# A change to a kernel

A Trainium2 kernel in raw Bass. Each change is traced through the code before it is run; then its result is given, and at the end why.

## The inputs

From the reference program:

~~~python
D_MODEL = 1024
BATCH = 1
SEQ = 512
DEPTH = 1
MEM_LEN = 256
D_MIX = D_MODEL
CONV_CH = D_MIX // 2
CONV_WIDTH = 31
DA_HEADS = 4
DA_HEAD_DIM = 64
DA_V_DIM = 2 * DA_HEAD_DIM
DA_WIDTH = DA_HEADS * DA_V_DIM
QK_COLS = DA_HEADS * 2 * DA_HEAD_DIM
IN_COLS = 2 * CONV_CH + 2 * QK_COLS + DA_WIDTH
X_HEADS = 4
X_HEAD_DIM = D_MODEL // X_HEADS
D_FF = 2816
ROPE_THETA = 10000.0
Q_BLOCK = 128
NORM_EPS = 1e-6
NEG_INF = -1e30
kernel_name = "hybrid_conformer_diffattn_macaron_block"
_drawn_inputs = setup_inputs
def setup_inputs(seed: int = 0) -> dict:
    key = jax.random.key(seed)
    ks = jax.random.split(key, 32)
    f32 = jnp.float32
    def w(k, shape, fan_in):
        return jax.random.normal(k, shape, f32) * (fan_in ** -0.5)
    def gain(k, shape):
        return 1.0 + 0.01 * jax.random.normal(k, shape, f32)
    def small(k, shape, s=0.01):
        return s * jax.random.normal(k, shape, f32)
    L = DEPTH
    x = jax.random.normal(ks[0], (BATCH, SEQ, D_MODEL), f32)
    mem = jax.random.normal(ks[1], (BATCH, MEM_LEN, D_MODEL), f32)
    offsets = jax.random.randint(ks[2], (BATCH, 1), 0, 1024, dtype=jnp.int32)
    positions = (offsets + jnp.arange(SEQ, dtype=jnp.int32)[None, :]).astype(jnp.int32)
    return {
        "x": x,
        "mem": mem,
        "positions": positions,
        "ffn1_norm": gain(ks[3], (L, D_MODEL)),
        "ffn1_w_gu": w(ks[4], (L, D_MODEL, 2 * D_FF), D_MODEL),
        "ffn1_w_down": w(ks[5], (L, D_FF, D_MODEL), D_FF),
        "mix_norm": gain(ks[6], (L, D_MODEL)),
        "w_in": w(ks[7], (L, D_MODEL, IN_COLS), D_MODEL),
        "conv_w": w(ks[8], (L, CONV_WIDTH, CONV_CH), CONV_WIDTH),
        "conv_b": small(ks[9], (L, CONV_CH)),
        "conv_ln_g": gain(ks[10], (L, CONV_CH)),
        "conv_ln_b": small(ks[11], (L, CONV_CH)),
        "lambda_q1": small(ks[12], (L, DA_HEAD_DIM), 0.1),
        "lambda_k1": small(ks[13], (L, DA_HEAD_DIM), 0.1),
        "lambda_q2": small(ks[14], (L, DA_HEAD_DIM), 0.1),
        "lambda_k2": small(ks[15], (L, DA_HEAD_DIM), 0.1),
        "da_norm_g": gain(ks[16], (L, DA_V_DIM)),
        "w_out": w(ks[17], (L, D_MIX, D_MODEL), D_MIX),
        "xattn_norm": gain(ks[18], (L, D_MODEL)),
        "mem_norm": gain(ks[19], (L, D_MODEL)),
        "w_xq": w(ks[20], (L, D_MODEL, D_MODEL), D_MODEL),
        "w_xkv": w(ks[21], (L, D_MODEL, 2 * D_MODEL), D_MODEL),
        "w_xo": w(ks[22], (L, D_MODEL, D_MODEL), D_MODEL),
        "ffn2_norm": gain(ks[23], (L, D_MODEL)),
        "ffn2_w_gu": w(ks[24], (L, D_MODEL, 2 * D_FF), D_MODEL),
        "ffn2_w_down": w(ks[25], (L, D_FF, D_MODEL), D_FF),
        "final_norm": gain(ks[26], (D_MODEL,)),
    }
def setup_inputs(seed=0):
    import zlib
    import numpy as np
    out = dict(_drawn_inputs(seed))
    spreads = {}
    factors = {'ffn1_norm': 8.0,
     'mix_norm': 6.052,
     'conv_b': 39.782,
     'conv_ln_g': 200.0,
     'conv_ln_b': 200.0,
     'lambda_q2': 116.898,
     'da_norm_g': 200.0,
     'xattn_norm': 30.037,
     'mem_norm': 27.585,
     'ffn2_norm': 199.33,
     'final_norm': 177.047}
    for name, (base, spread) in spreads.items():
        noise = np.random.default_rng([zlib.crc32(name.encode()), seed]).standard_normal(out[name].shape)
        drawn = base * np.exp(spread * noise) if base else spread * noise
        out[name] = __import__('jax').numpy.asarray(drawn.astype(out[name].dtype))
    for name, factor in factors.items():
        out[name] = (out[name] * factor).astype(out[name].dtype)
    return out
~~~

## The kernel

This version passes the check below. Parts that the changes do not touch are left out, as marked.

~~~python
import math
from contextlib import ExitStack
import numpy as np
import concourse.bass as bass
from concourse import mybir
ALU = mybir.AluOpType
ACT = mybir.ActivationFunctionType
AX = mybir.AxisListType
F32 = mybir.dt.float32
F32R = mybir.dt.float32r
I32 = mybir.dt.int32
P = 128
T = 512
D = 1024
DC = D // P
FF = 2816
FC = FF // P
M = 256
MT = M // P
TT = T // P
CONV = 512
CC = CONV // P
TAPS = 31
PAD = TAPS - 1
HEADS = 4
HD = 64
# ... lines 27 to 33 left out
Q0, K0, V0 = 2 * CONV, 2 * CONV + 512, 2 * CONV + 1024
N_GU, N_DOWN = FC, 12
GU1, DOWN1 = 0, FC
# ... lines 37 to 42 stand in the diff
XQ = WO + 4
XO = XQ + 4
GU2 = XO + 4
DOWN2 = GU2 + FC
# ... lines 47 to 50 left out
C_BIAS, LN_G, LN_B, DA_G = 48, 52, 56, 60
# ... lines 52 to 61 left out
def hybrid_layer(nc, x, mem, positions, ffn1_norm, ffn1_w_gu, ffn1_w_down, mix_norm, w_in, conv_w,
# ... lines 63 to 66 left out
    with ExitStack() as ctx:
        def at(name, offset, shape, dt=F32):
            return nc.alloc_sbuf_tensor_at(name, shape, dt, offset=base + offset)
        def sem(name):
            return ctx.enter_context(nc.semaphore(name))
        KB = 1024
# ... lines 73 to 76 left out
        A, R = 64 * KB, 96 * KB
        S = 192 * KB
# ... lines 79 to 89 left out
        conv = at("conv", R + 52 * KB + 256, [P, CC, T])
        ln_r = at("ln_r", R + 60 * KB + 256, [P, T])
# ... lines 92 to 94 left out
        mem_rows = at("mem_rows", R + 88 * KB, [P, MT, D])
# ... lines 96 to 99 left out
        xp_hi, xp_lo = at("xp_hi", A, [P, XH, MT, T], F32R), at("xp_lo", A + 16 * KB, [P, XH, MT, T], F32R)
        y_T, y_rows = at("y_T", A, [P, DC, T]), at("y_rows", A + 16 * KB, [P, TT, D])
        r_bc = at("r_bc", S, [P, T])
        ss = at("ss", S + 2 * KB, [P, T])
        sq = at("sq", S + 4 * KB, [P, T])
        hf = at("hf", S + 6 * KB, [P, 2, T])
        ident = at("ident", S + 10 * KB, [P, P])
        ones = at("ones", S + 10 * KB + 512, [P, P])
        par = at("par", S + 11 * KB + 512, [P, 64])
        cw = at("cw", S + 12 * KB, [P, 128])
        small = at("small", S + 12 * KB + 512, [P, 128])
        ang_c, ang_s = at("ang_c", S + 13 * KB, [P, T]), at("ang_s", S + 15 * KB, [P, T])
        cmask = at("cmask", S + 15 * KB, [P, T])
        pr = at("pr", S + 17 * KB, [P, 2, T])
        aT_hi, aT_lo = at("aT_hi", S + 21 * KB, [P, 2, T], F32R), at("aT_lo", S + 25 * KB, [P, 2, T], F32R)
        u_hi = [at(f"u_hi{c}", o, [P, T], F32R) for c, o in enumerate(
            (R + 48 * KB, R + 50 * KB, S + 13 * KB, R + 60 * KB + 256))]
        u_lo = at("u_lo", R + 52 * KB + 256, [P, CC, T], F32R)
        par_rows, cw_rows = at("par_rows", S + 21 * KB, [P, P]), at("cw_rows", S + 21 * KB + 512, [P, P])
        pos_i, pos_f = at("pos_i", S + 22 * KB, [1, T], I32), at("pos_f", S + 24 * KB, [1, T])
        lam_in, lam_pr = at("lam_in", S + 26 * KB, [HD, 4]), at("lam_pr", S + 26 * KB + 64, [HD, 2])
        eps, inv_freq, rope_sign = small[:, 0:1], small[:, 1:2], small[:, 2:3]
# ... lines 122 to 128 left out
        o_rows = hf[:, 0, :]
        proj = ctx.enter_context(nc.psum_tensor("proj", [P, 4, T], F32))
# ... lines 131 to 133 left out
        w_landed = [sem(f"w_landed{b}") for b in range(2)]
        w_hi_done, w_lo_done, w_used = sem("w_hi_done"), sem("w_lo_done"), sem("w_used")
        par_landed, x_landed, mem_landed = sem("par_landed"), [sem(f"x_landed{t}") for t in range(TT)], sem("mem_landed")
        consts_set, ident_set, par_turned, par_set = sem("consts_set"), sem("ident_set"), sem("par_turned"), sem("par_set")
        pos_ready, pos_bc, ang_ready, rope_step, rope_ready = (sem("pos_ready"), sem("pos_bc"), sem("ang_ready"),
                                                               sem("rope_step"), sem("rope_ready"))
        lam_prod, lam_sums, lam_exped, lam_set = sem("lam_prod"), sem("lam_sums"), sem("lam_exped"), sem("lam_set")
        x_turned, hT_ready, xg_hi_done, xg_lo_done = sem("x_turned"), sem("hT_ready"), sem("xg_hi_done"), sem("xg_lo_done")
        sq_done, tail_sq, ss_done, stat_done, std_done, r_done = (sem("sq_done"), sem("tail_sq"), sem("ss_done"), sem("stat_done"),
                                                         sem("std_done"), sem("r_done"))
        col_stat, col_std, col_r = sem("col_stat"), sem("col_std"), sem("col_r")
        gate_sum, gate_scaled, up_scaled, silu_done = sem("gate_sum"), sem("gate_scaled"), sem("up_scaled"), sem("silu_done")
        hidden_done, h_hi_done, h_lo_done = sem("hidden_done"), sem("h_hi_done"), sem("h_lo_done")
        raw_evac, gate_r, value_r, sig_done, u_done = (sem("raw_evac"), sem("gate_r"), sem("value_r"),
                                                       sem("sig_done"), sem("u_done"))
        pad_set, conv_step, conv_done = sem("pad_set"), sem("conv_step"), sem("conv_done")
        trig_done, table_done = sem("trig_done"), sem("table_done")
# ... lines 151 to 157 stand in the diff
                                                                sem("mkv_hi_done"), sem("mkv_lo_done"))
        scores_done, cmask_set, max_done, exp_done = sem("scores_done"), sem("cmask_set"), sem("max_done"), sem("exp_done")
        sum_rd, ratio_set, attn_done, a_turned = sem("sum_rd"), sem("ratio_set"), sem("attn_done"), sem("a_turned")
        aT_hi_done, aT_lo_done, pv_done = sem("aT_hi_done"), sem("aT_lo_done"), sem("pv_done")
        o_copied, o_sq, o_std, o_rd, o_scaled, o_turned, o_hi_done, o_lo_done = (
            sem("o_copied"), sem("o_sq"), sem("o_std"), sem("o_rd"), sem("o_scaled"), sem("o_turned"),
            sem("o_hi_done"), sem("o_lo_done"))
        ln_mean, ln_centered, ln_sq, ln_acc, ln_var, ln_std, ln_rd, ln_scaled, ln_silu, ln_hi, ln_lo = (
            sem("ln_mean"), sem("ln_centered"), sem("ln_sq"), sem("ln_acc"), sem("ln_var"), sem("ln_std"),
            sem("ln_rd"), sem("ln_scaled"), sem("ln_silu"), sem("ln_hi"), sem("ln_lo"))
        xq_scaled, xq_hi_done, xq_lo_done = sem("xq_scaled"), sem("xq_hi_done"), sem("xq_lo_done")
        xs_done, x_max, x_exp, x_rd, x_norm, x_turn, xp_hi_done, xp_lo_done = (
            sem("xs_done"), sem("x_max"), sem("x_exp"), sem("x_rd"), sem("x_norm"),
            sem("x_turn"), sem("xp_hi_done"), sem("xp_lo_done"))
        xpv_done, xo_hi_done, xo_lo_done = sem("xpv_done"), sem("xo_hi_done"), sem("xo_lo_done")
        y_turned, y_copied_act, y_copied_dve, y_scaled, y_stored = (
            sem("y_turned"), sem("y_copied_act"), sem("y_copied_dve"), sem("y_scaled"), sem("y_stored"))
# ... lines 175 to 190 left out
        def _(sp):
            def load(b, halves, wait=None):
                if wait is not None:
                    sp.wait_ge(w_lo_done, wait)
                for dst, src in halves:
                    sp.dma_start(dst, src).then_inc(w_landed[b], 16)
# ... lines 197 to 214 left out
            for t in range(TT):
                sp.dma_start(x_rows[:, t, :], x[0, t * P:(t + 1) * P, :]).then_inc(x_landed[t], 16)
            for b in range(2):
                load(b, gu_halves(0, b, b))
            with sp.Fori(1, FC // 2) as i:
                for b in range(2):
                    load(b, gu_halves(0, i * 2 + b, b), GU1 + i * 2 + b - 1)
            with sp.Fori(0, 2) as i:
                for q in range(2):
                    for g in range(3):
                        load((3 * q + g) % 2, down_halves(0, i * 2 + q, g, (3 * q + g) % 2),
                             DOWN1 + i * 6 + 3 * q + g - 1)
# ... lines 227 to 235 stand in the diff
                load(t % 2, square_halves(xkv_view, t * 256, t % 2), MK + t - 1)
            for t in range(4):
                load(t % 2, broad_halves(xkv_view, 4 * (t % 2), D + 512 * (t // 2), t % 2), MV + t - 1)
            for first, view in ((WO, out_view), (XQ, xq_view), (XO, xo_view)):
                for t in range(4):
                    load(t % 2, square_halves(view, t * 256, t % 2), first + t - 1)
            with sp.Fori(0, FC // 2) as i:
                for b in range(2):
                    load(b, gu_halves(1, i * 2 + b, b), GU2 + i * 2 + b - 1)
            with sp.Fori(0, 2) as i:
# ... lines 246 to 249 left out
            for t in range(TT):
                sp.wait_ge(y_scaled, t + 1)
                sp.dma_start(out[0, t * P:(t + 1) * P, :], y_rows[:, t, :]).then_inc(y_stored, 16)
            sp.wait_ge(y_stored, 16 * TT)
        @block.scalar
        def _(act):
            def split_hi(n, b):
                act.activation(w_hi[b][:, :], w_raw[b][:, :], ACT.Copy).then_inc(w_hi_done, 1)
            def next_hi(n, b):
                act.wait_ge(w_used, n + 1)
                act.wait_ge(w_landed[b], n * 16 + (64 - 16 * b))
                split_hi(n + 2, b)
            def std_of_tokens(phase, d):
                act.wait_ge(stat_done, phase + 1)
                act.activation(r_bc[:, :], stat[:, :], ACT.Sqrt, bias=eps, scale=1.0 / d).then_inc(std_done, 1)
            def tail_squares(done):
                act.wait_ge(hT_ready, done + DC)
                for j in range(2):
                    act.activation(hf[:, j, :], hT[:, DC - 2 + j, :], ACT.Square).then_inc(tail_sq, 1)
# ... lines 269 to 284 left out
            for c in range(DC):
# ... lines 286 to 290 left out
                act.activation(xa_hi[:, c, :], hT[:, c, :], ACT.Copy,
                               scale=par[:, G_FFN1 + c:G_FFN1 + c + 1]).then_inc(xg_hi_done, 1)
            tail_squares(0)
            def gate_up(i, b, f, tile):
# ... lines 295 to 297 left out
                act.wait_ge(hidden_done, c + 1)
                act.activation(h_hi[:, bass.ds(2 * i + b, 1), :], hf[:, b:b + 1, :], ACT.Copy).then_inc(h_hi_done, 1)
                next_hi(n, b)
            def ffn(f, tile):
# ... lines 302 to 304 left out
                with act.Fori(1, FC // 2) as i:
                    for b in range(2):
                        gate_up(i, b, f, tile)
            def residual_hi(hi, done, gain, chunk):
                act.wait_ge(hT_ready, done + chunk + 1)
# ... lines 310 to 315 stand in the diff
                        if g == 2:
                            for j in range(2):
                                residual_hi(xa_hi, 8, G_MIX, i * 4 + 2 * q + j)
                        next_hi(DOWN1 + i * 6 + 3 * q + g, (3 * q + g) % 2)
            act.wait_ge(h_lo_done, FC)
# ... lines 321 to 324 left out
            act.wait_ge(up_scaled, FC)
            std_of_tokens(1, D)
            act.wait_ge(col_stat, 1)
            act.activation(r_col, turn[:, 0:TT], ACT.Sqrt, bias=eps, scale=1.0 / D).then_inc(col_std, 1)
            def raw_copy(dst, m, j, scale=1.0):
                act.activation(dst, proj[:, 2 * (m % 2) + j, :], ACT.Copy, scale=scale).then_inc(raw_evac, 1)
# ... lines 331 to 333 left out
            def memory_norm():
                act.wait_ge(mem_landed, 16)
# ... lines 336 to 341 left out
                act.activation(mem_r, mem_ss, ACT.Sqrt, bias=eps, scale=1.0 / D).then_inc(mem_std, 1)
            def memory_scale():
                act.wait_ge(mem_rd, 1)
                for t in range(MT):
                    act.activation(mem_rows[:, t, :], mem_rows[:, t, :], ACT.Copy,
                                   scale=mem_r[:, t:t + 1]).then_inc(mem_scaled, 1)
            for m, (kind, c) in enumerate(MIX_ORDER):
                act.wait_ge(w_used, MIX + m + 1)
                if kind == "c":
                    if c >= 2:
                        act.wait_ge(u_done, c - 1)
# ... lines 353 to 375 left out
            def memT_high(c):
                bank, o = (score[:, c // 2, :] if c < 4 else proj[:, c // 2 - 2, :]), (c % 2) * M
                act.wait_ge(mem_turned, c // 2 + 1)
                act.activation(memT_hi[:, c, :], bank[:, o:o + M], ACT.Copy,
                               scale=par[:, G_MEM + c:G_MEM + c + 1]).then_inc(memT_hi_done, 1)
# ... lines 381 to 393 stand in the diff
                for a in range(2):
                    act.wait_ge(max_done, 2 * s + a + 1)
# ... lines 396 to 398 left out
                    act.activation(probs(s, a)[:, 0:w], score_bank(s)[:, a, 0:w], ACT.Exp, bias=neg_max[:, k:k + 1],
                                   scale=-1.0, accum_out=row_sum[:, k:k + 1]).then_inc(exp_done, 1)
# ... lines 401 to 406 left out
            def mem_high(t):
                if t < 4:
                    act.wait_ge(w_used, MK + t + 1)
                    act.activation(mk_hi[:, 2 * t:2 * t + 2, :].rearrange("p j m -> p (j m)"), proj[:, t % 2, :],
                                   ACT.Copy).then_inc(mkv_hi_done, 1)
                elif t % 2:
                    act.wait_ge(w_used, MK + t + 1)
                    half = (t - 4) // 2
                    act.activation(mv_hi[:, :, 512 * half:512 * half + 512], proj[:, 0:2, :],
                                   ACT.Copy).then_inc(mkv_hi_done, 1)
            def o_outputs(h):
                act.wait_ge(pv_done, 4 * h + 4)
                if h >= 1:
                    act.wait_ge(o_turned, h)
                for i in range(TT):
# ... lines 422 to 427 stand in the diff
                        act.wait_ge(o_sq, 4 * h + i)
                    act.activation(sq[:, 0:P], o_rows[:, i * P:(i + 1) * P], ACT.Square,
                                   accum_out=o_ss[:, i:i + 1]).then_inc(o_sq, 1)
                act.wait_ge(o_sq, 4 * h + 4)
                act.activation(o_ss, o_ss, ACT.Sqrt, bias=eps, scale=1.0 / P).then_inc(o_std, 1)
            def o_high(h):
# ... lines 434 to 452 stand in the diff
                        act.activation(conv[:, c, :], conv[:, c, :], ACT.Silu, bias=par[:, LN_B + c:LN_B + c + 1],
                                       scale=par[:, LN_G + c:LN_G + c + 1]).then_inc(ln_silu, 1)
                if s == 10:
# ... lines 456 to 465 stand in the diff
                    for j in range(2):
                        residual_hi(hi, done, gain, 2 * t + j)
                    if t == 3:
                        tail_squares(done)
                    next_hi(first + t, t % 2)
            out_tiles(WO, xb_hi, 16, G_XATTN)
            act.wait_ge(value_r, CC)
# ... lines 473 to 476 left out
            def x_exps(s):
                for j in range(2):
# ... lines 479 to 482 left out
                    act.activation(pr[:, s % 2, j * M:(j + 1) * M], score[:, s % 2, j * M:(j + 1) * M], ACT.Exp,
                                   bias=neg_max[:, k:k + 1], accum_out=row_sum[:, k:k + 1]).then_inc(x_exp, 1)
# ... lines 485 to 512 left out
            for pair in range(4):
                for g in range(3):
                    if g == 2:
                        for j in range(2):
                            c = 2 * pair + j
                            act.wait_ge(hT_ready, 32 + c + 1)
                            act.activation(y_T[:, c, :], hT[:, c, :], ACT.Copy,
                                           scale=par[:, G_FINAL + c:G_FINAL + c + 1]).then_inc(xg_hi_done, 1)
# ... lines 521 to 531 left out
        def _(pool):
# ... lines 533 to 585 left out
            for m, (kind, c) in enumerate(MIX_ORDER):
                b = c % 2
                next_lo(MIX + m, m % 2)
                if kind == "c":
                    pool.wait_ge(raw_evac, 2 * m + 2)
                    pool.wait_ge(r_done, 2)
                    pool.tensor_tensor(c_raw[:, b, 0, :], c_raw[:, b, 0, :], r_bc[:, :], ALU.mult).then_inc(gate_r, 1)
                    pool.tensor_tensor(c_raw[:, b, 1, :], c_raw[:, b, 1, :], r_bc[:, :], ALU.mult).then_inc(value_r, 1)
                    pool.wait_ge(value_r, c + 1)
                    pool.wait_ge(sig_done, c + 1)
                    if c >= 2:
                        pool.wait_ge(conv_done, c - 1)
                    pool.tensor_tensor(u_pad[b][:, PAD:PAD + T], c_raw[:, b, 1, :], c_raw[:, b, 0, :],
                                       ALU.mult).then_inc(u_done, 1)
                else:
                    pool.wait_ge(swapped[b], 64 * (c // 2 + 1))
                    pool.wait_ge(table_done, 2)
                    for j in range(2):
                        pool.tensor_tensor(q_swap[:, b, j, :], q_swap[:, b, j, :], ang_s[:, :],
                                           ALU.mult).then_inc(q_sin, 1)
                    for j in range(2):
                        pool.wait_ge(q_sin, 2 * c + j + 1)
                        pool.wait_ge(q_cos, 2 * c + j + 1)
                        pool.tensor_tensor(q_raw[:, b, j, :], q_raw[:, b, j, :], q_swap[:, b, j, :],
                                           ALU.add).then_inc(q_rot, 1)
            pool.wait_ge(q_sin, 2 * HEADS)
            pool.memset(cmask[:, :], 0.0).then_inc(cmask_set, 1)
            pool.wait_ge(cmask_set, 1)
            pool.affine_select(out=cmask[:, T - P:], in_=cmask[:, T - P:], compare_op=ALU.is_ge, fill=NEG, base=0,
                               pattern=[[-1, P]], channel_multiplier=1).then_inc(cmask_set, 1)
            next_lo(VT, 0)
# ... lines 617 to 623 stand in the diff
                            pool.tensor_tensor(ss[:, :], conv[:, 0, :], conv[:, 0, :], ALU.mult).then_inc(ln_acc, 1)
                        else:
                            pool.wait_ge(ln_acc, c)
# ... lines 627 to 633 stand in the diff
            def out_tiles(first, phase):
                for t in range(4):
                    next_lo(first + t, t % 2)
                    for c in (2 * t, 2 * t + 1):
                        if c < DC - 2:
# ... lines 639 to 648 left out
        def _(dve):
# ... lines 650 to 658 left out
            def low_of_gained(lo, hi, done, gain, chunk):
                dve.wait_ge(xg_hi_done, done + chunk + 1)
                dve.scalar_tensor_tensor(out=lo[:, bass.ds(chunk, 1), :], in0=hT[:, bass.ds(chunk, 1), :],
                                         scalar=par[:, bass.ds(gain + chunk, 1)],
                                         in1=hi[:, bass.ds(chunk, 1), :].bitcast(F32),
                                         op0=ALU.mult, op1=ALU.subtract).then_inc(xg_lo_done, 1)
# ... lines 665 to 703 left out
            def residual(q, j, chunk, factor):
                dve.scalar_tensor_tensor(out=hT[:, bass.ds(chunk, 1), :], in0=proj[:, 2 * q + j:2 * q + j + 1, :],
                                         scalar=factor, in1=hT[:, bass.ds(chunk, 1), :],
                                         op0=ALU.mult, op1=ALU.add).then_inc(hT_ready, 1)
            ffn(0, GU1)
            dve.wait_ge(lam_exped, 1)
            with dve.Fori(0, 2) as i:
                for q in range(2):
                    for g in range(3):
                        n = DOWN1 + i * 6 + 3 * q + g
                        if g == 2:
                            dve.wait_ge(w_used, n + 1)
# ... lines 716 to 720 left out
            dve.scalar_tensor_tensor(out=neg_lam, in0=lam_exp[:, 1:2], scalar=-LAMBDA_INIT, in1=lam_exp[:, 0:1],
                                     op0=ALU.add, op1=ALU.subtract).then_inc(lam_set, 1)
            dve.tensor_scalar(da_gain, par[:, DA_G:DA_G + 1], 1.0 - LAMBDA_INIT, None, ALU.mult).then_inc(lam_set, 1)
# ... lines 724 to 726 left out
            dve.wait_ge(r_done, 2)
            dve.wait_ge(trig_done, 2)
            dve.tensor_tensor(ang_c[:, :], ang_c[:, :], r_bc[:, :], ALU.mult).then_inc(table_done, 1)
# ... lines 730 to 745 stand in the diff
                for j in range(2):
                    dve.wait_ge(swapped[h % 2], 64 * (h // 2 + 1))
                    dve.tensor_tensor(q_raw[:, h % 2, j, :], q_raw[:, h % 2, j, :], ang_c[:, :],
                                      ALU.mult).then_inc(q_cos, 1)
            def low_qk(h):
                dve.wait_ge(qk_hi_done, h + 1)
                dve.tensor_tensor(qk_lo[:, h, :, :], q_raw[:, h % 2, :, :], qk_hi[:, h, :, :].bitcast(F32),
                                  ALU.subtract).then_inc(qk_lo_done, 1)
            def memory_inverse():
                dve.wait_ge(mem_std, 1)
# ... lines 756 to 766 stand in the diff
                dve.scalar_tensor_tensor(out=memT_lo[:, c, :], in0=bank[:, o:o + M],
# ... lines 768 to 780 stand in the diff
                    k = 2 * (s % 2) + a
                    dve.wait_ge(scores_done, 2 * s + a + 1)
                    bank = score_bank(s)[:, a, 0:w]
                    dve.tensor_tensor_reduce(bank, bank, cmask[:, T - w:], -1.0, -NEG, ALU.add, ALU.min,
                                             accum_out=neg_max[:, k:k + 1]).then_inc(max_done, 1)
            def combine(s):
                w, k, n = (s % 4 + 1) * P, 2 * (s % 2), 2 * (s % 8)
                dve.wait_ge(exp_done, 2 * s + 2)
                dve.reciprocal(inverse[:, n:n + 2], row_sum[:, k:k + 2]).then_inc(sum_rd, 1)
                dve.wait_ge(sum_rd, s + 1)
                dve.tensor_scalar(ratio[:, s % 2:s % 2 + 1], inverse[:, n + 1:n + 2], neg_lam, row_sum[:, k:k + 1],
                                  ALU.mult, ALU.mult).then_inc(ratio_set, 1)
                dve.wait_ge(ratio_set, s + 1)
                dve.scalar_tensor_tensor(out=probs(s, 0)[:, 0:w], in0=probs(s, 1)[:, 0:w], scalar=ratio[:, s % 2:s % 2 + 1],
                                         in1=probs(s, 0)[:, 0:w], op0=ALU.mult, op1=ALU.add).then_inc(attn_done, 1)
            def aT_low(s):
                w = (s % 4 + 1) * P
                dve.wait_ge(aT_hi_done, s + 1)
                dve.tensor_tensor(aT_lo[:, s % 2, 0:w], turn[:, 0:w], aT_hi[:, s % 2, 0:w].bitcast(F32),
                                  ALU.subtract).then_inc(aT_lo_done, 1)
            def mem_low(t):
                if t < 4:
                    dve.wait_ge(mkv_hi_done, t + 1)
                    dve.tensor_tensor(mk_lo[:, 2 * t:2 * t + 2, :].rearrange("p j m -> p (j m)"), proj[:, t % 2, :],
                                      mk_hi[:, 2 * t:2 * t + 2, :].rearrange("p j m -> p (j m)").bitcast(F32),
                                      ALU.subtract).then_inc(mkv_lo_done, 1)
                elif t % 2:
                    half = (t - 4) // 2
                    dve.wait_ge(mkv_hi_done, 4 + half + 1)
                    dve.tensor_tensor(mv_lo[:, :, 512 * half:512 * half + 512], proj[:, 0:2, :],
                                      mv_hi[:, :, 512 * half:512 * half + 512].bitcast(F32),
                                      ALU.subtract).then_inc(mkv_lo_done, 1)
            def o_norm(h):
                dve.wait_ge(o_std, h + 1)
                dve.reciprocal(o_r, o_ss).then_inc(o_rd, 1)
                dve.wait_ge(o_rd, h + 1)
                for i in range(TT):
                    dve.tensor_scalar(o_rows[:, i * P:(i + 1) * P], o_rows[:, i * P:(i + 1) * P], o_r[:, i:i + 1],
                                      None, ALU.mult).then_inc(o_scaled, 1)
            def o_low(h):
                dve.wait_ge(o_hi_done, h + 1)
                dve.scalar_tensor_tensor(out=xa_lo[:, 4 + h, :], in0=turn[:, :], scalar=da_gain,
                                         in1=xa_hi[:, 4 + h, :].bitcast(F32), op0=ALU.mult,
                                         op1=ALU.subtract).then_inc(o_lo_done, 1)
# ... lines 825 to 848 stand in the diff
                    for c in range(CC):
# ... lines 850 to 857 stand in the diff
            o_low(HEADS - 1)
            def out_tiles(first, hi, lo, done, gain):
                for t in range(4):
                    dve.wait_ge(w_used, first + t + 1)
# ... lines 862 to 867 left out
            def xq_low(h):
                dve.wait_ge(w_used, XQ + h + 1)
# ... lines 870 to 872 left out
                for j in range(2):
                    dve.scalar_tensor_tensor(out=hf[:, j, :], in0=proj[:, 2 * (h % 2) + j, :], scalar=XSCALE,
                                             in1=r_bc[:, :], op0=ALU.mult, op1=ALU.mult).then_inc(xq_scaled, 1)
# ... lines 876 to 939 left out
        def _(pe):
# ... lines 941 to 978 left out
            def gate_up(i, b, f, tile, first=None):
# ... lines 980 to 984 left out
                for j in range(2):
                    for k in range(DC):
                        if first is not None and b == 0 and j == 0:
                            pe.wait_ge(xg_lo_done, first + k + 1)
                        last = product(proj[:, 2 * b + j, :], cols(b, k, j), (xa_hi[:, k, :], xa_lo[:, k, :]),
                                       k == 0, k == DC - 1)
                    last.then_inc(w_used if j else gate_sum, 1)
            def ffn(f, tile, first, down):
# ... lines 993 to 998 left out
                with pe.Fori(0, 2) as i:
                    for q in range(2):
                        for g, (f0, f1) in enumerate(GROUPS):
                            b = (3 * q + g) % 2
                            pe.wait_ge(w_lo_done, down + i * 6 + 3 * q + g + 1)
                            pe.wait_ge(h_lo_done, FC * f + f1)
                            if g == 0:
                                pe.wait_ge(up_scaled, FC * (f + 1))
                                pe.wait_ge(hT_ready, first + 8 + i * 4 + 2 * q - 2)
                            for j in range(2):
                                for k in range(f0, f1):
                                    last = product(proj[:, 2 * q + j, :], cols(b, k - f0, j, f1 - f0),
                                                   (h_hi[:, k, :], h_lo[:, k, :]), k == 0, k == FC - 1)
                            last.then_inc(w_used, 1)
            pe.wait_ge(hT_ready, DC)
            ffn(0, GU1, 0, DOWN1)
            def turn_memory(first):
                if first == 0:
                    pe.wait_ge(mem_scaled, MT)
# ... lines 1018 to 1024 stand in the diff
                        o = (c % 2) * M + t * P
                        last = pe.transpose(bank[:, o:o + P], mem_rows[:, t, c * P:(c + 1) * P], ident[:, :])
                    if c % 2:
                        last.then_inc(mem_turned, 1)
            def column_pair(n, m, x, ready=None):
                pe.wait_ge(w_lo_done, n + 1)
                for j in range(2):
                    for k in range(DC):
                        if ready is not None and j == 0:
                            ready(k)
                        last = product(proj[:, 2 * (m % 2) + j, :], cols(n % 2, k, j), x(k), k == 0, k == DC - 1)
                last.then_inc(w_used, 1)
# ... lines 1037 to 1045 left out
                    column_stats(turn, 1)
                if m == 6:
                    turn_memory(0)
# ... lines 1049 to 1060 stand in the diff
                w = (i + 1) * P
                pe.wait_ge(qk_lo_done, h + 1)
                if s >= 2:
                    pe.wait_ge(exp_done, 2 * (s - 1))
# ... lines 1065 to 1071 stand in the diff
                    k = [t[half, h, 1, 0:w] for t in (qk_hi, qk_lo)]
                    product(score_bank(s)[:, a, 0:w], q, k, True, True).then_inc(scores_done, 1)
            def turn_probs(s):
# ... lines 1075 to 1097 left out
            def turn_outputs(h):
                pe.wait_ge(o_scaled, 4 * h + 4)
                pe.wait_ge(aT_lo_done, min(4 * h + 8, 16))
                for i in range(TT):
                    last = pe.transpose(turn[:, i * P:(i + 1) * P], o_rows[:, i * P:(i + 1) * P], ident[:, :])
                last.then_inc(o_turned, 1)
            def mem_tile(t):
                n, b = MK + t, t % 2
# ... lines 1106 to 1117 stand in the diff
                    pe.wait_ge(mkv_lo_done, 5)
                if t < 4:
                    for j in range(2):
                        for k in range(DC):
                            last = product(proj[:, b, j * M:(j + 1) * M], cols(b, k, j),
                                           (memT_hi[:, k, :], memT_lo[:, k, :]), k == 0, k == DC - 1)
                else:
                    for mt in range(MT):
                        for k in range(4):
                            kk = 4 * b + k
                            w = [broad(w_[b])[:, k, :] for w_ in (w_hi, w_lo)]
# ... lines 1129 to 1136 stand in the diff
                    turn_probs(s)
                if s + 2 < 16:
                    scores(s + 2)
                if s >= 1:
                    attend(s - 1)
                if s >= 7 and s % 4 == 3:
# ... lines 1143 to 1157 stand in the diff
                b = t % 2
                for k in range(DC - 1) if part == 0 else (DC - 1,):
                    if t == 0 and j == 0 and part == 0:
# ... lines 1161 to 1164 left out
                    last = product(proj[:, 2 * b + j, :], cols(b, k, j), mixed(k), k == 0, k == DC - 1)
                return last
            pe.wait_ge(w_lo_done, WO + 1)
            pe.wait_ge(mkv_lo_done, 6)
# ... lines 1169 to 1174 left out
            pe.wait_ge(o_lo_done, HEADS)
            mixed_part(0, 0, 1)
            mixed_part(0, 1, 1).then_inc(w_used, 1)
            mixed_part(1, 1, 0)
            mixed_part(1, 0, 1)
            mixed_part(1, 1, 1).then_inc(w_used, 1)
# ... lines 1181 to 1293 left out
def rope_constants():
    half = HD // 2
# ... lines 1296 to 1311 left out
~~~

## The check

Each version is built for the chip and then run in the instruction-level simulator with its race detector on. The run must end, and the outputs must be finite and agree with the reference within bounds. A version can fail by a data race, a semaphore race, a deadlock, NaN or inf, wrong values, a read of memory that it has not written, or a refusal by the build. The simulator fills memory that was never written with NaN and refuses most reads of bytes that still belong to an earlier tile. The race detector takes semaphore waits and drains, with what follows from them, as order. Queue order serves between TensorE's matmuls and transposes, except in the row-tile case below; on another engine it does not order a compute instruction's write after an earlier compute instruction's read, whatever the distance. It also counts as data races, when nothing orders them, two engines on one PSUM bank and 32-partition quadrant, reads included; two matmuls from different row tiles of one tiling mode into one bank and quadrant; and two Pool instructions in which different Q7 cores both read or both write the same 16 partitions, the cores being counted from each operand's start partition. A wait on an engine's compute instruction covers its earlier compute instructions. Most reads of SBUF or PSUM bytes last written under another tensor's name are refused, padding included.

## Change 1, to the kernel above

~~~diff
--- before.py
+++ after.py
@@ -37,6 +37,7 @@
 MIX = DOWN1 + N_DOWN
 MIX_ORDER = [("c", 0), ("c", 1), ("q", 0), ("c", 2), ("q", 1), ("c", 3), ("q", 2), ("q", 3)]
 VT = MIX + len(MIX_ORDER)
+V_TOKENS = (2, 3, 0, 1)
 MK = VT + 2
 MV = MK + 4
 WO = MV + 4
@@ -151,7 +152,7 @@
         swapped = [sem(f"swapped{b}") for b in range(2)]
         q_cos, q_sin, q_rot, qk_hi_done, qk_lo_done = (sem("q_cos"), sem("q_sin"), sem("q_rot"),
                                                        sem("qk_hi_done"), sem("qk_lo_done"))
-        v_hi_done, v_lo_done = sem("v_hi_done"), sem("v_lo_done")
+        v_summed, v_hi_done, v_lo_done = sem("v_summed"), sem("v_hi_done"), sem("v_lo_done")
         mem_sq, mem_std, mem_rd, mem_scaled, mem_turned = (sem("mem_sq"), sem("mem_std"), sem("mem_rd"),
                                                            sem("mem_scaled"), sem("mem_turned"))
         memT_hi_done, memT_lo_done, mkv_hi_done, mkv_lo_done = (sem("memT_hi_done"), sem("memT_lo_done"),
@@ -227,9 +228,6 @@
             for m, (kind, c) in enumerate(MIX_ORDER):
                 c0, c1 = (CONV + c * P, c * P) if kind == "c" else (Q0 + c * P, K0 + c * P)
                 load(m % 2, pair_halves(in_view, c0, c1, m % 2), MIX + m - 1)
-                if m == 2:
-                    sp.wait_ge(hidden_done, FC)
-                    sp.dma_start(mem_rows[:, :, :], mem[0].rearrange("(t p) d -> p t d", p=P)).then_inc(mem_landed, 16)
             for k in range(2):
                 load(k, broad_halves(in_view, 4 * k, V0, k), VT + k - 1)
             for t in range(4):
@@ -310,6 +308,8 @@
                 act.activation(hi[:, bass.ds(chunk, 1), :], hT[:, bass.ds(chunk, 1), :], ACT.Copy,
                                scale=par[:, bass.ds(gain + chunk, 1)]).then_inc(xg_hi_done, 1)
             ffn(0, GU1)
+            act.wait_ge(hidden_done, FC)
+            act.dma_start(mem_rows[:, :, :], mem[0].rearrange("(t p) d -> p t d", p=P)).then_inc(mem_landed, 16)
             with act.Fori(0, 2) as i:
                 for q in range(2):
                     for g in range(3):
@@ -381,13 +381,13 @@
             next_hi(VT, 0)
             high_qk(HEADS - 1)
             act.wait_ge(col_r, 1)
-            act.wait_ge(w_used, VT + 2)
-            for t in range(TT):
+            for n, t in enumerate(V_TOKENS):
+                if n < TT - 1:
+                    act.wait_ge(v_summed, n + 1)
+                else:
+                    act.wait_ge(w_used, VT + 2)
                 act.activation(v_hi[:, t, :], proj[:, t, :], ACT.Copy, scale=r_col[:, t:t + 1]).then_inc(v_hi_done, 1)
             for c in range(4):
-                memT_high(c)
-            next_hi(VT + 1, 1)
-            for c in range(4, DC):
                 memT_high(c)
             def exps(s):
                 w = (s % 4 + 1) * P
@@ -422,6 +422,7 @@
                     k = 2 * ((4 * h + i) % 8)
                     act.activation(o_rows[:, i * P:(i + 1) * P], stat[:, i * P:(i + 1) * P], ACT.Copy,
                                    scale=inverse[:, k:k + 1]).then_inc(o_copied, 1)
+            def o_squares(h):
                 for i in range(TT):
                     act.wait_ge(o_copied, 4 * h + i + 1)
                     if h or i:
@@ -434,19 +435,26 @@
                 act.wait_ge(o_turned, h + 1)
                 act.activation(xa_hi[:, 4 + h, :], turn[:, :], ACT.Copy, scale=da_gain).then_inc(o_hi_done, 1)
             exps(0)
+            for c in range(4, DC):
+                memT_high(c)
             exps(1)
+            next_hi(VT + 1, 1)
             for s in range(17):
                 if s < 16:
                     aT_high(s)
+                if s >= 4 and s % 4 == 0:
+                    o_outputs(s // 4 - 1)
                 if s + 2 < 16:
                     exps(s + 2)
                 if s in (2, 4, 6, 8, 12, 16):
                     mem_high({2: 0, 4: 1, 6: 2, 8: 3, 12: 5, 16: 7}[s])
+                if s in (5, 9, 13):
+                    o_squares((s - 5) // 4)
                 if s % 2 and s < 16:
                     next_hi(MK + s // 2, s // 2 % 2)
-                if s == 4:
+                if s == 6:
                     act.wait_ge(ln_var, 1)
-                    act.activation(ln_r[:, :], proj[:, 0, :], ACT.Sqrt, bias=eps, scale=1.0 / CONV).then_inc(ln_std, 1)
+                    act.activation(ln_r[:, :], proj[:, 1, :], ACT.Sqrt, bias=eps, scale=1.0 / CONV).then_inc(ln_std, 1)
                 if s == 9:
                     for c in range(CC):
                         act.wait_ge(ln_scaled, c + 1)
@@ -456,10 +464,9 @@
                     for c in range(CC):
                         act.wait_ge(ln_silu, c + 1)
                         act.activation(u_hi[c][:, :], conv[:, c, :], ACT.Copy).then_inc(ln_hi, 1)
-                if s >= 4 and s % 4 == 0:
-                    o_outputs(s // 4 - 1)
                 if s >= 7 and s % 4 == 3:
                     o_high((s - 7) // 4)
+            o_squares(HEADS - 1)
             o_high(HEADS - 1)
             def out_tiles(first, hi, done, gain):
                 for t in range(4):
@@ -617,7 +624,7 @@
             next_lo(VT + 1, 1)
             for s in range(1, 16, 2):
                 next_lo(MK + s // 2, s // 2 % 2)
-                if s == 1:
+                if s == 3:
                     for c in range(CC):
                         pool.wait_ge(ln_centered, c + 1)
                         if c == 0:
@@ -627,7 +634,7 @@
                             pool.tensor_tensor(sq[:, :], conv[:, c, :], conv[:, c, :], ALU.mult).then_inc(ln_sq, 1)
                             pool.wait_ge(ln_sq, c)
                             pool.tensor_tensor(ss[:, :], ss[:, :], sq[:, :], ALU.add).then_inc(ln_acc, 1)
-                if s == 5:
+                if s == 7:
                     pool.wait_ge(ln_rd, 1)
                     for c in range(CC):
                         pool.tensor_tensor(conv[:, c, :], conv[:, c, :], ln_r[:, :], ALU.mult).then_inc(ln_scaled, 1)
@@ -730,16 +737,18 @@
             dve.scalar_tensor_tensor(out=ang_s[:, :], in0=ang_s[:, :], scalar=rope_sign, in1=r_bc[:, :],
                                      op0=ALU.mult, op1=ALU.mult).then_inc(table_done, 1)
             dve.wait_ge(table_done, 2)
-            def convolve(c, between):
+            def convolve(c, first, end, between={}):
                 u, y = u_pad[c % 2], conv[:, c, :]
-                dve.wait_ge(u_done, c + 1)
-                dve.tensor_scalar(y, u[:, 0:T], cw[:, c:c + 1], par[:, C_BIAS + c:C_BIAS + c + 1], ALU.mult,
-                                  ALU.add).then_inc(conv_step, 1)
-                for j in range(1, TAPS):
-                    dve.wait_ge(conv_step, (TAPS - 1) * c + j)
-                    dve.scalar_tensor_tensor(out=y, in0=u[:, j:j + T], scalar=cw[:, CC * j + c:CC * j + c + 1], in1=y,
-                                             op0=ALU.mult, op1=ALU.add).then_inc(
-                                                 conv_done if j == TAPS - 1 else conv_step, 1)
+                for j in range(first, end):
+                    if j == 0:
+                        dve.wait_ge(u_done, c + 1)
+                        dve.tensor_scalar(y, u[:, 0:T], cw[:, c:c + 1], par[:, C_BIAS + c:C_BIAS + c + 1], ALU.mult,
+                                          ALU.add).then_inc(conv_step, 1)
+                    else:
+                        dve.wait_ge(conv_step, (TAPS - 1) * c + j)
+                        dve.scalar_tensor_tensor(out=y, in0=u[:, j:j + T], scalar=cw[:, CC * j + c:CC * j + c + 1],
+                                                 in1=y, op0=ALU.mult, op1=ALU.add).then_inc(
+                                                     conv_done if j == TAPS - 1 else conv_step, 1)
                     if (c, j) in between:
                         between[c, j]()
             def rotate(h):
@@ -756,11 +765,12 @@
                 dve.reciprocal(mem_r, mem_r).then_inc(mem_rd, 1)
             between = {(1, 3): lambda: rotate(0), (1, 20): lambda: low_qk(0),
                        (2, 1): lambda: rotate(1), (2, 12): memory_inverse, (2, 20): lambda: low_qk(1),
-                       (3, 1): lambda: rotate(2), (3, 12): lambda: low_qk(2),
-                       (3, 18): lambda: rotate(3), (3, 30): lambda: low_qk(3)}
+                       (3, 0): lambda: rotate(2), (3, 10): lambda: low_qk(2)}
             dve.wait_ge(pad_set, 2)
-            for c in range(CC):
-                convolve(c, between)
+            for c in range(CC - 1):
+                convolve(c, 0, TAPS, between)
+            convolve(CC - 1, 0, 14, between)
+            rotate(3)
             def memT_low(c):
                 bank, o = (score[:, c // 2, :] if c < 4 else proj[:, c // 2 - 2, :]), (c % 2) * M
                 dve.wait_ge(memT_hi_done, c // 2 * 2 + 2)
@@ -768,13 +778,13 @@
                                          scalar=par[:, G_MEM + c:G_MEM + c + 1],
                                          in1=memT_hi[:, c, :].bitcast(F32), op0=ALU.mult,
                                          op1=ALU.subtract).then_inc(memT_lo_done, 1)
-            for t in range(TT):
-                dve.wait_ge(v_hi_done, t + 1)
+            for n, t in enumerate(V_TOKENS):
+                if n == 2:
+                    low_qk(3)
+                dve.wait_ge(v_hi_done, n + 1)
                 dve.scalar_tensor_tensor(out=v_lo[:, t, :], in0=proj[:, t, :], scalar=r_col[:, t:t + 1],
                                          in1=v_hi[:, t, :].bitcast(F32), op0=ALU.mult,
                                          op1=ALU.subtract).then_inc(v_lo_done, 1)
-            for c in range(4):
-                memT_low(c)
             def maxima(s):
                 w = (s % 4 + 1) * P
                 for a in range(2):
@@ -825,24 +835,29 @@
             dve.wait_ge(lam_set, 2)
             dve.wait_ge(cmask_set, 2)
             maxima(0)
+            for c in range(4):
+                memT_low(c)
+            combine(0)
             for c in range(4, DC):
                 memT_low(c)
             maxima(1)
             for s in range(17):
                 if s < 16:
-                    combine(s)
+                    aT_low(s)
+                if s + 1 < 16:
+                    combine(s + 1)
                 if s + 2 < 16:
                     maxima(s + 2)
-                if s < 16:
-                    aT_low(s)
+                if s in (1, 3):
+                    convolve(CC - 1, *((14, 22) if s == 1 else (22, TAPS)))
                 if s in (2, 4, 6, 8, 12, 16):
                     mem_low({2: 0, 4: 1, 6: 2, 8: 3, 12: 5, 16: 7}[s])
-                if s == 2:
+                if s == 4:
                     dve.wait_ge(ln_mean, 1)
                     for c in range(CC):
-                        dve.scalar_tensor_tensor(out=conv[:, c, :], in0=proj[:, 1, :], scalar=-1.0 / CONV,
+                        dve.scalar_tensor_tensor(out=conv[:, c, :], in0=proj[:, 0, :], scalar=-1.0 / CONV,
                                                  in1=conv[:, c, :], op0=ALU.mult, op1=ALU.add).then_inc(ln_centered, 1)
-                if s == 5:
+                if s == 7:
                     dve.wait_ge(ln_std, 1)
                     dve.reciprocal(ln_r[:, :], ln_r[:, :]).then_inc(ln_rd, 1)
                 if s == 11:
@@ -850,8 +865,8 @@
                         dve.wait_ge(ln_hi, c + 1)
                         dve.tensor_tensor(u_lo[:, c, :], conv[:, c, :], u_hi[c][:, :].bitcast(F32),
                                           ALU.subtract).then_inc(ln_lo, 1)
-                if s >= 5 and s % 4 == 1:
-                    o_norm((s - 5) // 4)
+                if s in (6, 10, 14):
+                    o_norm((s - 6) // 4)
                 if s >= 7 and s % 4 == 3:
                     o_low((s - 7) // 4)
             o_norm(HEADS - 1)
@@ -1018,7 +1033,7 @@
                     pe.wait_ge(ang_ready, 1)
                     pe.wait_ge(lam_exped, 1)
                 else:
-                    pe.wait_ge(v_lo_done, 2)
+                    pe.wait_ge(v_lo_done, TT)
                 for c in range(first, first + 4):
                     bank = score[:, c // 2, :] if first == 0 else proj[:, c // 2 - 2, :]
                     for t in range(MT):
@@ -1049,12 +1064,14 @@
             pe.wait_ge(raw_evac, 2 * len(MIX_ORDER))
             for half in range(2):
                 pe.wait_ge(w_lo_done, VT + half + 1)
-                for t in range(TT):
+                for t in V_TOKENS:
                     for k in range(4):
                         kk = 4 * half + k
                         w = [broad(w_[half])[:, k, :] for w_ in (w_hi, w_lo)]
                         xt = [x_[:, kk, t * P:(t + 1) * P] for x_ in (xa_hi, xa_lo)]
                         last = product(proj[:, t, :], xt, w, kk == 0, kk == DC - 1)
+                    if half and t != V_TOKENS[-1]:
+                        last.then_inc(v_summed, 1)
                 last.then_inc(w_used, 1)
             def scores(s):
                 h, i = divmod(s, 4)
@@ -1065,7 +1082,7 @@
                 elif s == 1:
                     pe.wait_ge(memT_lo_done, 4)
                 else:
-                    pe.wait_ge(v_lo_done, TT)
+                    pe.wait_ge(v_lo_done, 2)
                 for a in range(2):
                     half = slice(a * HD, (a + 1) * HD)
                     q = [t[half, h, 0, i * P:(i + 1) * P] for t in (qk_hi, qk_lo)]
@@ -1106,12 +1123,10 @@
                 pe.wait_ge(w_lo_done, n + 1)
                 if t == 0:
                     pe.wait_ge(memT_lo_done, DC)
-                if t == 1:
+                if t == 2:
                     pe.wait_ge(ln_centered, CC)
-                if t == 2:
+                if t == 3:
                     pe.wait_ge(ln_std, 1)
-                if t == 3:
-                    pe.wait_ge(mkv_lo_done, 2)
                 if t == 4:
                     pe.wait_ge(mkv_lo_done, 4)
                 if t == 6:
@@ -1129,8 +1144,8 @@
                             xt = [x_[:, kk, mt * P:(mt + 1) * P] for x_ in (memT_hi, memT_lo)]
                             last = product(proj[:, mt, :], xt, w, kk == 0, kk == DC - 1)
                 last.then_inc(w_used, 1)
+            scores(0)
             turn_memory(4)
-            scores(0)
             scores(1)
             for s in range(17):
                 if s < 16:
@@ -1143,15 +1158,16 @@
                     turn_outputs((s - 7) // 4)
                 if s % 2 and s < 16:
                     mem_tile(s // 2)
-                if s == 2:
+                if s == 4:
+                    pe.wait_ge(mkv_lo_done, 1)
                     pe.wait_ge(conv_done, CC)
                     for c in range(CC):
-                        last = pe.matmul(proj[:, 1, :], ones[:, :], conv[:, c, :], start=(c == 0), stop=(c == CC - 1))
+                        last = pe.matmul(proj[:, 0, :], ones[:, :], conv[:, c, :], start=(c == 0), stop=(c == CC - 1))
                     last.then_inc(ln_mean, 1)
-                if s == 4:
-                    pe.wait_ge(mkv_lo_done, 1)
+                if s == 6:
+                    pe.wait_ge(mkv_lo_done, 2)
                     pe.wait_ge(ln_acc, CC)
-                    pe.matmul(proj[:, 0, :], ones[:, :], ss[:, :], start=True, stop=True).then_inc(ln_var, 1)
+                    pe.matmul(proj[:, 1, :], ones[:, :], ss[:, :], start=True, stop=True).then_inc(ln_var, 1)
             def mixed(k):
                 return (u_hi[k][:, :], u_lo[:, k, :]) if k < CC else (xa_hi[:, k, :], xa_lo[:, k, :])
             def mixed_part(t, j, part):
~~~

### Trace

1. The hunks in order.
   - `V_TOKENS = (2, 3, 0, 1)` is new, as is semaphore `v_summed`.
   - The `mem_rows` load moves from SP (after mix tile 2) to the ACT queue after `ffn(0, GU1)`; it keeps `mem_landed`.
   - ACT: the V evacuation follows V_TOKENS with per-bank waits. memT_high 4..7 moves behind `exps(0)`, and `next_hi(VT + 1, 1)` behind `exps(1)`.
   - ACT: `o_outputs` is split into copies and `o_squares`, and moved earlier. The ln Sqrt moves to s==6 on proj bank 1.
   - Pool: ln squares at s==3, scaling at s==7.
   - DVE: `convolve` takes ranges, `rotate(3)` and `low_qk(3)` move, and the main loop is reordered with combine one step ahead.
   - PE: new waits in turn_memory, scores and mem_tile. scores(0) precedes turn_memory(4). ln_mean is at s==4 on bank 0, ln_var at s==6 on bank 1.

2. Memory load. ACT waits `hidden_done >= FC` and issues into `mem_rows` at R+88K. The old SP code had that same wait, later in time. Do the bytes at R+88K..96K hold anything down0 reads, such as h_hi or h_lo? h_hi and h_lo are 22 x 2 KiB = 44 KiB each, which fits R..R+88K; mem_rows is MT*D*4 = 8 KiB at R+88K..R+96K, ending exactly at S = 192K. The layout lines 79 to 89 and 92 to 94 are left out, so this is inference for `h_hi` and `h_lo`. The hidden_done guard points to a gate/up temporary there, and that wait is kept. The ACT load is HWDGE and neither casts nor transposes. SP's other work no longer matters to it, and memory_norm waits `mem_landed` 16.

3. V evacuation. PE half 1 increments v_summed after tokens 2, 3, 0, and `w_used` after token 1. ACT waits v_summed 1, 2, 3 and then VT+2 for t = 2, 3, 0, 1, each on its own bank. DVE waits v_hi_done n+1 and reads the same bank after ACT. PE is then on other banks, so no bank is shared. In half 0, `last.then_inc(w_used,1)` stays outside the token loop. For t=1 in half 1, `last` gets only w_used, so no instruction increments twice.

4. turn_memory(4) writes `proj[:, c // 2 - 2, :]` for c = 4..7, banks 0 and 1. It waits v_lo_done TT=4, which covers tokens 0 and 1 last in order. The old count 2 met tokens 0 and 1 first, so the change matches. Scores for s not 0 or 1 wait `v_lo_done, 2`, meaning tokens 2 and 3, banks 2 and 3. score_bank(s) is left out; it is probably score for even s and proj 2:4 for odd s. If so, which branch belongs to s==1?

5. The branches read: an unseen first one, `elif s == 1: memT_lo_done 4`, `else: v_lo_done 2`. The first is probably `if s >= 2: exp_done 2(s-1)`, so else is s==0. Score(0) then sits on proj 2:4, and score(1) on `score`, which holds memT chunks 0..3 (banks c//2 = 0, 1). That is consistent: s=1 waits memT_lo 4, and s=0 needs banks 2 and 3 free, which is tokens 2 and 3.

6. Startup deadlock check.
   - PE: V, scores(0) waits qk_lo_done 1..HEADS (h=0 gives 1) and v_lo 2; turn_memory(4) waits v_lo 4; scores(1) waits memT_lo 4.
   - ACT: V hi x4, memT_high(0..3), exps(0) (max_done 1, 2), memT_high(4..7) (mem_turned 3, 4), exps(1).
   - DVE: v_lo of 2, 3; low_qk(3); v_lo of 0, 1; maxima(0); memT_low 0..3; combine(0); memT_low 4..7; maxima(1).
   - DVE maxima(0) needs scores 0, from PE after v_lo 2. combine(0) needs exps(0), which ACT issues after memT_high 0..3, needing mem_turned 2 from turn_memory(0). memT_low 4 needs ACT memT_high 4, 5, needing turn_memory(4), needing v_lo 4. No cycle.
   - `low_qk(3)` waits qk_hi_done 4: ACT `high_qk(3)` precedes the V copies and needs q_rot after rotate(3), which precedes this on DVE. Pool's q_rot needs q_cos, also from rotate(3).

7. Weight buffers. `next_hi(VT+1, 1)` splits MK+1's weights into buffer 1 after w_used VT+2, now after exps(1). It is called with n = VT+1, splitting n+2 = MK+1. exps(1) needs maxima(1), after scores(1), which needs no MK weights. mem_tile(0) at s=1 needs MK, split by `next_hi(VT, 0)` and Pool. Pool's `next_lo(VT + 1, 1)` waits on w_hi_done, so it is only later. SP's loads wait w_lo_done; no cycle.

8. Conv split. convolve(3, 0, 14) performs j=0..13, convolve at s==1 does 14..21, s==3 does 22..30. The wait is 90+j with each earlier step counted, and `conv_done` at j=30. between (3,0) and (3,10) are inside the first part. (3,0) is reachable because tap j=0 now runs inside the loop that holds the `in between` test; (1,3), (1,20), (2,1), (2,12), (2,20) remain hit. rotate(2) after j=0 of c=3: `swapped[0]` 128 needs loads of q2. Mix order has ("c",3) then q2: PE's m=6 needs raw buffer release, and Pool u_done for c=3 precedes Pool's q2. Formerly at (3,1), so one tap earlier changes no dependency.

9. rotate(3) after tap 13: Pool q3 needs rotate(3), ACT needs q_rot. Pool's q3 swap buffer for b=1 waits earlier h=1 low, done at (2,20). low_qk(2) precedes rotate(3). Default `between={}` is only read.

10. Does the delayed convolution collide with bytes reused in attention? conv at R+52K+256, 8 KiB, ends R+60K+256. u_pad addresses are left out. u_hi[0], u_hi[1] at R+48K and R+50K seem to overlay u_pad (2 x 2168 bytes from R+48K fit up to R+52K+256). They are written at s==10 after conv_done. The u_pad read now lasts to s==3; attention buffers written at s<3 include mem_T, mk, v and probs. cw and par are constants. probs(s,a) addresses are unseen: the pr buffer plus perhaps others at S+17K..21K. cw_rows at S+21K were consumed long before. ang_c at S+13K was last read by rotate(3), and u_hi[2] is written at s==10. cmask at S+15K is set after q_sin 8, unaffected.

11. mk_hi at s=2 and memT bytes: where do they lie? Their declarations are left out. The old ln steps at s==2 already used conv while memT and mk were live, but u_pad was dead by then. The u_pad slots match u_hi[0] and u_hi[1], whose writes wait for conv through ln_silu, so the extended life is guarded if nothing else overlays them.

12. Main loop on DVE: aT_low(s), combine(s+1), maxima(s+2). PE: turn_probs(s), scores(s+2), attend(s-1). ACT: aT_high(s), [o_outputs], exps(s+2). aT_low(0) needs aT_hi(0), needs turn_probs(0), needs combine(0), done earlier. combine(s+1) needs exps(s+1), issued by ACT in the prior trip. maxima(s+2) needs scores(s+2), waiting exp_done 2(s+1) = exps(s) done. But does scores(s+2) overwrite score_bank(s) only after ACT exps(s)? Yes.
    Ratio slots: ratio[s%2] for s+1 replaces s-1, consumed on DVE by combine(s-1), covered by its own attn_done chain? The write at s+1 follows a read of ratio by combine(s-1), both DVE. DVE waited aT_hi_done s+1, behind turn_probs(s), behind attn_done s+1, covering combine(s-1). Closed.

13. row_sum slot k = 2(s%2): exps(s+2) on ACT overwrites row_sum of s, read by combine(s). ACT aT_high(s) waits a_turned s+1, after attn_done s+1. Closed. probs(s+2): same, if it has two slots, since turn_probs(s) has read them. neg_max slots: maxima(s+2) overwrites neg_max of s, read by exps(s); covered by combine(s)'s exp_done 2s+2.

14. `inverse` slot n = 2(s%8). combine(s+1) overwrites the entry of s-7. o_outputs(h) reads k = 2((4h+i)%8) for s' = 4h..4h+3. At DVE trip s, combine(s+1) with s+1=8 overwrites slot 0, read by o_outputs(0) i=0. Trip s=7: before it DVE needs exp_done 18 = exps(8), issued by ACT in trip 6, after o_outputs(0) in trip 4. Covered. For s+1=12: exps(12) is in ACT trip 10, o_outputs(1) in trip 8. Closed.

15. o_outputs(h) at ACT trip s=4h+4, now before exps(s+2), waits `pv_done 4h+4`. attend(s-1)=attend(4h+3) on PE runs in trip s after scores(s+2), which waits exp_done 2(s+1), i.e. exps(s) from trip s-2. attend needs aT_lo of s-1. No cycle. It also waits `o_turned, h`: turn_outputs(h-1) is at PE trip s=4h+3, needing o_scaled 4h. o_norm(h-1) at DVE trip 6, 10, 14, o_squares(h-1) at ACT trip 5, 9, 13, in trip 4h+1; before 4h+3. Fine. stat is rewritten by attend(4h+4) in PE trip 4h+5, whose guard lies in omitted attend lines, likely o_copied.

16. turn_outputs(0) at trip 7 writes `turn`, after aT_lo_done min(8,16)=8, i.e. aT_low(7). DVE's aT_low(7) heads trip 7. Then turn_probs(8) must wait o_lo_done 1: DVE o_low(0) in trip 7 at its end, needing ACT o_high(0) at the end of trip 7. DVE in trip 7 first does combine(8), maxima(9), then the ln reciprocal waiting ln_std. ACT ln_std at trip 6 waits ln_var from PE trip 6. Good.

17. The Square writes `sq[:, 0:P]` and Pool's sq writes meet here. ACT o_squares(0) is now in trip 5, writing sq. Pool writes sq in its s==3 block: ln squares for c=1..3, after ln_centered 4 from DVE trip 4. What orders Pool's `ss += sq` read (ln_acc 4) before ACT's trip 5 Square? Formerly ACT waited ln_var in trip 4 before o_outputs(0) in that trip, and ln_var follows ln_acc 4. Now the ACT ln_var wait sits at s==6, after o_squares(0) at s==5.

18. Follow other chains up to ACT trip 5. `if h or i` skips the sq guard for the first Square, whose only wait is o_copied 1. ACT has waited a_turned 6 (PE turn_probs(5)), max_done for exps(7), mkv things of tiles 0 and 1. DVE's part: maxima(7) in DVE trip 5, after DVE ln_centered in trip 4, not after Pool. PE's: scores(7) precedes mem_tile(2). PE waits ln_acc only at s==6. Does ACT depend on Pool's later work? Pool's loop does next_lo(MK+0) at s=1, next_lo(MK+1) at s=3, then the ln squares, then next_lo(MK+2) at s=5. w_lo_done for MK+2's split (n+2 = MK+2) comes from next_lo(MK, 0) at s=1, before the squares; MK+3 comes at s=3, also before. mem_tile(2) at PE trip 5 waits w_lo_done MK+3, met by the s=1 call. So nothing up to ACT trip 5 covers the squares.

19. The ranges coincide: Pool's `tensor_tensor(sq[:, :], ...)` writes and `ss + sq` reads, ACT `activation(sq[:, 0:P], ..., ACT.Square)` writes. Both are at S+4K under one name. In time ACT trip 5 could fall within Pool's three square/add pairs, giving wrong ln sums too, but the missing order suffices for the detector.

20. Remaining places. ln_mean on bank 0 at s==4 waits mkv_lo_done 1; mem_tile(2) writes bank 0 after ln_centered; ln_var on bank 1 waits mkv_lo 2, mem_tile(3) waits ln_std. These are consistent. conv scaling by Pool at s==7 and SiLU at ACT s==9 wait counts. PE trip 4 waits conv_done from DVE trip 3; no cycle.

21. Weighing: the only open access is `sq`, where moving the ACT `ln_var` wait to s==6 leaves o_squares(0) at s==5 unordered with Pool's ln_sq/ln_acc work. No printed line closes it. The values of the wait counts hold and no deadlock is met. The forecast is a data race between ScalarE and Pool on `sq[:, 0:P]`.

Verdict before the run: it fails with a data race (chance of passing: 12 in 100).

### Result

The version failed with a data race.

~~~text
RaceCondition: Single-core race (core 0)
WRITE(sq_91) without proper synchronization with prior op WRITE(sq_91) which is Pool instruction #115, but this WRITE is only synchronized with Pool instructions through #109.
Prior Instruction I-1660 :  PL TensorTensor wait:S[ln_acc]>=2 out=[dt.float32@sq_91_set:[[512, 128], [1, 512]]] in=[dt.float32@conv_71_set+1024:[[2048, 128], [1, 512]], dt.float32@conv_71_set+1024:[[2048, 128], [1, 512]]] op=AluOpType.mult  update:S[ln_sq]++1
Current Instruction I-938 : ACT Activation wait:S[o_copied]>=1 out=[dt.float32@sq_91_set:[[512, 128], [1, 128]], dt.float32@small_97_set+42:[[128, 128], [1, 1]]] in=[dt.float32@hf_92_set:[[1024, 128], [1, 128]], 0, 1, 0] func=ActivationFunctionType.Square  update:S[o_sq]++1
~~~

## Trying a fix

Step 17 found it: the current instruction, ACT's Square behind `o_copied` 1, writes `sq`, ordered only through Pool #109; the prior write, Pool #115 behind `ln_acc` 2, is c = 2's square. ACT must await `ln_acc` CC, covering the last add, before `o_squares(0)`.

~~~diff
--- before.py
+++ after.py
@@ -424,4 +424,6 @@
                                    scale=inverse[:, k:k + 1]).then_inc(o_copied, 1)
             def o_squares(h):
+                if h == 0:
+                    act.wait_ge(ln_acc, CC)
                 for i in range(TT):
                     act.wait_ge(o_copied, 4 * h + i + 1)
~~~

The fourth `ln_acc` increment comes from Pool's final add, after its last use of `sq`, so every Square follows. Pool needs `ln_centered` from DVE trip 4 and weights split by ACT trip 3; neither needs ACT past the new wait in trip 5, so no cycle appears. The remaining risk is a hidden second fault, likely in left-out attention waits or where `u_pad`, now read longer, shares bytes. A pass is more likely than not. Chance of passing: 80 in 100.

The patched version passed the check.

The run confirms in the simulator that the wait closes the race and exposes no deadlock; the patched version was not run on a chip. The patch cures the fault: Pool's last add must finish before the first Square. It gives up any overlap of `o_squares(0)` with Pool's sums. The forecast's account of what Pool needs rests partly on `next_lo`, whose body is left out. No other printed place needs mending.

## Why change 1 failed

The check decides: accesses of two engines to the same bytes, at least one of them a write, need an order from semaphore waits or drains. Before the change, ACT's `ln_var` wait in trip 4 gave it, since PE signals `ln_var` behind `ln_acc` CC.

The Trainium skill's architecture overview calls unsynced concurrent access a real hazard. On a chip, an ACT write between a Pool square and its add would spoil the layer-norm sum for the first 128 tokens. Whether the timing meets that is not run.

The trace in hindsight. The forecast was right, by the right cause; steps 17, 18 and 19 decide it and hold, except for one count in step 17: Pool waits `ln_centered` c + 1 before each square, so only the square of c = 3 waits for 4. Step 4 is false where it says that scores for s other than 0 or 1 wait `v_lo_done, 2`: the branches give that wait to s == 0, as step 5 goes on to find. Step 5 is false where it calls the first branch unseen: `if s >= 2:` with `pe.wait_ge(exp_done, 2 * (s - 1))` is printed in the kernel. The guess about `score_bank` in step 4 is the reverse of what step 5 infers. Step 10 puts `cw_rows` at S + 21 KB, but it starts 512 bytes later. None of these slips touches the forecast. Steps 4, 5, 7, 10, 11, 12, 13, 15, 16 and 18 rest partly on left-out lines: the banks of `score_bank`, the `u_pad` and `probs` addresses, the guards in `turn_probs` and `attend`, and the body of `next_lo`. Step 2 infers what lies at R + 88 KB. The patched version keeps all of these lines and adds one wait, so its pass settles these doubts for the simulator. The trace named no second fault, and the run showed none.

To carry over. When a semaphore wait is moved later on an engine, list the instructions that now run before it and check each buffer they read or write against the work that the wait used to cover on other engines.
